# A change to a kernel

A Trainium2 kernel in raw Bass. Each change is traced through the code before it is run; then its result is given, and at the end why.

## The inputs

From the reference program:

~~~python
D_MODEL = 1024
BATCH = 1
SEQ = 512
DEPTH = 2
HEAD_DIM = 64
H_A = D_MODEL // HEAD_DIM
KV_A = 4
G_A = H_A // KV_A
WINDOW_A = 128
BLOCK_A = 128
H_B = D_MODEL // HEAD_DIM
DILATED_GROUPS = ((128, 1), (512, 4), (2048, 16))
N_GROUPS_B = len(DILATED_GROUPS)
BLOCK_B = 64
D_FF = -(-8 * D_MODEL // (3 * 256)) * 256
RMS_EPS = 1e-6
NEG = -1e30
DEPTH_2 = 1
CTX_LEN = 256
GRID_W = 64
H_M = 8
D_HM = 64
W_M = H_M * D_HM
H_R = 8
D_HR = 64
W_R = H_R * D_HR
MIX_W = W_M + W_R
W_LORA = 64
A_LORA = 64
G_LORA = 128
CONV_K = 3
CONV_CH = 2 * W_M + 3 * W_R
SECTION_WIDTHS = (W_M, W_M, W_R, W_R, W_R, W_M, W_M, 4 * H_M, W_LORA, W_LORA, A_LORA, G_LORA)
IN_COLS = sum(SECTION_WIDTHS)
SPLIT_POINTS = tuple(int(v) for v in np.cumsum(SECTION_WIDTHS)[:-1])
CHUNK = 64
N_GROUPS = 4
E_PER_GROUP = 8
N_EXPERTS = N_GROUPS * E_PER_GROUP
TOP_K_IN_GROUP = 2
D_EXPERT = 512
MOE_BLOCK = 256
ALPHA = (2.0 * DEPTH_2) ** 0.25
BETA = (8.0 * DEPTH_2) ** -0.25
DECAY_SCALE = math.exp(-0.5)
def setup_inputs(seed=0):
    out = dict(first_inputs(seed))
    for name, value in second_inputs(seed + 1).items():
        if name != "x":
            out[name + "_2"] = value
    return out
def setup_inputs(seed=0):
    import zlib
    import numpy as np
    out = dict(_drawn_inputs(seed))
    spreads = {}
    factors = {'norm_mix': 3.337,
     'sink_a': 21.344,
     'ctx_2': 3.955,
     'c_ctx_2': 3.542,
     'm_bias_i_2': 14.157,
     'm_bias_f_2': 2.698,
     'm_norm_w_2': 4.641,
     'r_kk_2': 138.409,
     'r_ka_2': 3.158,
     'r_norm_w_2': 4.119,
     'r_norm_b_2': 19.394,
     'ln2_b_2': 2.823,
     'rt_g_b_2': 19.681,
     'rt_e_b_2': 14.563}
    for name, (base, spread) in spreads.items():
        noise = np.random.default_rng([zlib.crc32(name.encode()), seed]).standard_normal(out[name].shape)
        drawn = base * np.exp(spread * noise) if base else spread * noise
        out[name] = jnp.asarray(drawn.astype(out[name].dtype))
    for name, factor in factors.items():
        out[name] = (out[name] * factor).astype(out[name].dtype)
    return out
~~~

## The kernel

This version passes the check below. Parts that the changes do not touch are left out, as marked.

~~~python
from contextlib import ExitStack
import numpy as np
import concourse.bass as bass
from concourse import mybir
F32 = mybir.dt.float32
F32R = mybir.dt.float32r
U32 = mybir.dt.uint32
ALU = mybir.AluOpType
ACT = mybir.ActivationFunctionType
AX = mybir.AxisListType
P = 128
D = 1024
# ... lines 13 to 15 left out
DH = 64
# ... lines 17 to 33 left out
        self.ring, self.stream, self.loaded, self.used, self.units = ring, stream, loaded, used, units
# ... lines 35 to 62 left out
    def feed(self, sp, units, ahead=RING, first=0, rounds=0, between=None):
# ... lines 64 to 91 left out
    pe.matmul(dst, a[0], b[0], start=start, stop=False)
    pe.matmul(dst, a[0], b[1], start=False, stop=False)
    return pe.matmul(dst, a[1], b[0], start=False, stop=stop)
class Core:
    def __init__(self, nc):
        self.nc, self.retired = nc, []
    def semaphores(self, name, names):
        fresh = [self.nc.alloc_semaphore(f"{name}_{n}") for n in names]
# ... lines 100 to 105 left out
    def __init__(self, ctx, nc, c, x, h, gain, name, columns=0, fresh=False):
        self.c, self.x, self.h, self.gain, self.columns, self.fresh = c, x, h, gain, columns, fresh
# ... lines 108 to 181 left out
def ffn_stage(nc, c, w, h, x, gain, name, next_gain=None, ahead=1, rows=()):
    with ExitStack() as ctx:
        def sb(n, shape, dt=F32):
            return ctx.enter_context(nc.sbuf_tensor(f"{name}_{n}", shape, dt))
# ... lines 186 to 306 left out
class ContextNorm:
# ... lines 308 to 310 left out
        self.c, self.src, self.parts, self.rows, self.scale, self.shift, self.kept = c, src, parts, rows, scale, shift, kept
# ... lines 312 to 355 left out
    def place(self, act):
        for k in range(DC):
            act.wait_ge(self.scaled, k + 1)
            act.activation(self.src[:, k, :], self.src[:, k, :], ACT.Identity, bias=self.shift(k), scale=self.scale(k)).then_inc(self.placed, 1)
            if k >= 1:
                self.high(act, k - 1)
        self.high(act, DC - 1)
# ... lines 363 to 365 left out
def out_stage(nc, c, w, o, parts, x, name, kept=None, context=None):
    BANKS = 7 if context else 8
    with ExitStack() as ctx:
        chunk_done, added, o_hi_ready, o_ready, x_back, squared, added_up, *more = c.semaphores(
            name, ("chunk_done", "added", "o_hi_ready", "o_ready", "x_back", "squared", "added_up") + (ContextNorm.NAMES if context else ()))
        sq = Squares(c, x, ctx.enter_context(nc.sbuf_tensor(f"{name}_squares", [P, 2, T], F32)), (squared, added_up))
# ... lines 372 to 542 left out
class Modulation:
    NAMES = ("cleared", "spread_ready", "pick_ready", "rows_turned", "strips_added", "mod_ready", "mod1_ready")
    def __init__(self, ctx, nc, c, w, cond, bias, mod, mod1):
        def sb(n, shape):
            return ctx.enter_context(nc.sbuf_tensor(f"ada_{n}", shape, F32))
# ... lines 548 to 550 left out
        self.spread, self.pick, self.rows = sb("spread", [P, DC, ADA_WIDE]), sb("pick", [P, ADA_WIDE]), sb("rows", [P, self.n_out * P])
    def use(self, semaphores):
        self.cleared, self.spread_ready, self.pick_ready, self.rows_turned, self.strips_added, self.mod_ready, self.mod1_ready = semaphores
# ... lines 554 to 571 left out
        rows = self.rows[:, :].rearrange("p (m q i) -> p q m i", q=ADA_TILES, i=ADA_WIDE)
# ... lines 573 to 591 left out
def attention_stage(nc, c, w, items, name, sink, project=None, modulation=None):
    N = len(items)
# ... lines 594 to 598 left out
    with ExitStack() as ctx:
        def sb(n, shape):
            return ctx.enter_context(nc.sbuf_tensor(f"{name}_{n}", shape, F32))
# ... lines 602 to 616 left out
        def S(i, half):
# ... lines 618 to 620 left out
        def chunks_after(i):
            if not project or i >= N:
                return []
            pair, j = i // in_pair + 1, i % in_pair
# ... lines 625 to 788 left out
def attention_a_items(q, k_, v, dist, o):
    items = []
    for m in range(DC):
        heads = [m // 4 * 8 + m % 4 + 4 * half for half in range(2)]
        kvs = [m // 4 * 2 + half for half in range(2)]
        rows = [slice(half * DH, (half + 1) * DH) for half in range(2)]
        for b in range(TT):
            first, last = max(0, b - 1), min(TT, b + 2)
# ... lines 797 to 807 left out
        rows = [slice(half * DH, (half + 1) * DH) for half in range(2)]
# ... lines 809 to 820 left out
class ProjectB:
# ... lines 822 to 824 left out
    def copy(self, eng, w, pair, j, done, copied):
# ... lines 826 to 830 left out
        src, dst, rstd = self.c.bank[7][:, :], self.qk[pair % 2][:, j, :], self.c.rstd[:, :]
        if j != 1:
            src, rstd = (v.rearrange("p (i r) -> p r i", r=4) for v in (src, rstd))
            dst = dst.rearrange("p (r i) -> p r i", r=4)
# ... lines 835 to 909 left out
DM = 512
MC = DM // P
NH = 8
CTX = 256
TA = CTX + T
TAT = TA // P
# ... lines 916 to 926 left out
E_GROUPS, E_EACH = 4, 8
# ... lines 928 to 936 left out
        self.c, self.x, self.kept, self.h, self.scale, self.shift, self.pads, self.loads = c, x, kept, h, scale, shift, pads, loads
        self.z, self.sq = room[:, 0:DC, :], room[:, DC:DC + 2, :]
        self.mean, self.floor, self.x_scale, self.z_scale = (room[:, DC + 2 + n, :] for n in range(4))
        self.gain = lambda k: c.cols[:, gain + k:gain + k + 1]
# ... lines 941 to 945 left out
        for to, of in self.loads:
# ... lines 947 to 1006 left out
ORDER = ([0, 1, 2, 3, 4, 5], [1, 0, 5, 4, 3, 2])
SIDE = (0, 32)
# ... lines 1009 to 1019 left out
class Gates:
# ... lines 1021 to 1026 left out
        g.bm, g.rows = self.b, (self.low, self.reset, self.m)
    def use(self, semaphores):
        (self.dve_step, self.neg_ready, self.exp_ready, self.ln_ready, self.pre_ready, self.post_ready, self.turned, self.cleared) = semaphores
    def vector(self, dve):
# ... lines 1031 to 1046 left out
        for side, rev in ((slice(0, 32), False), (slice(32, GR), True)):
# ... lines 1048 to 1059 left out
        for d in range(2):
            side = slice(SIDE[d], SIDE[d] + 8)
# ... lines 1062 to 1086 left out
def project_in_stage(nc, c, w, h, u, pads, entry, gates, constants):
# ... lines 1088 to 1109 left out
    with nc.Block() as block:
# ... lines 1111 to 1126 left out
        def _(pe):
            entry.tensor(pe)
            for n, (kind, m) in enumerate(items):
# ... lines 1130 to 1134 left out
                first = P // 2 if kind == "lf" else 0
# ... lines 1136 to 1158 left out
        def _(act):
# ... lines 1160 to 1167 left out
            for n, (kind, m) in enumerate(items):
# ... lines 1169 to 1187 left out
                elif kind in ("li", "lf"):
                    dst, b = (u.li, u.bias[0:64, 0:1]) if kind == "li" else (u.lf, u.bias[0:64, 1:2])
# ... lines 1190 to 1266 left out
def mlstm_stage(nc, c, u, g, hsum):
    with ExitStack() as ctx:
        def sb(n, shape):
            return ctx.enter_context(nc.sbuf_tensor(f"ml_{n}", shape, F32))
# ... lines 1271 to 1285 left out
        with nc.Block() as block:
# ... lines 1287 to 1356 left out
            def _(dve):
# ... lines 1358 to 1383 left out
                for n, (d, p, t) in enumerate(steps):
                    following = shown[shown.index(n) + 1] if n in shown[:-1] else None
                    if p < TAT - 1:
# ... lines 1387 to 1390 left out
                        dve.tensor_tensor(kw[:, n % 2, :].rearrange("p (h e) -> p h e", e=DH),
                                          ktm[:, t, :].rearrange("p (h e) -> p h e", e=DH),
                                          wts.unsqueeze(2).broadcast_to([P, NH, DH]), ALU.mult).then_inc(kw_ready, 1)
# ... lines 1394 to 1400 left out
                    if t >= 2:
                        for q in range(2):
# ... lines 1403 to 1417 left out
                            hs = hsum[:, t - 2, :].rearrange("p (m a e) -> p a m e", a=2, e=DH)[:, q, :, :]
                            dve.tensor_tensor(hs, hs, hout[:, i % 2, :, :], ALU.add).then_inc(h_added, 1)
                            dve.wait_ge(h_added, i + 1)
                    if p < TAT - 1:
                        dve.wait_ge(gain_done, n + 1)
                        dve.tensor_tensor(state[:, d, :, :], state[:, d, :, :],
                                          g.decay[:, d, :, t:t + 1].broadcast_to([P, MC, DH + 1]), ALU.mult).then_inc(state_step, 1)
                        dve.wait_ge(state_step, 2 * n + 3)
                        dve.tensor_tensor(state[:, d, :, :], state[:, d, :, :],
# ... lines 1427 to 1433 stand in the diff
        def sb(n, shape):
            return ctx.enter_context(nc.sbuf_tensor(f"rp_{n}", shape, F32))
        sg, rates = sb("sg", [P, TAT, 2, DM]), sb("rates", [P, DM + 2 * (P + 2)])
        rn = nc.alloc_sbuf_tensor_at("rp_rn", [P, TA], F32, offset=c.x_at)
        lw = u.lw, nc.alloc_sbuf_tensor_at("rp_lw1", [P, TA], F32, offset=c.x_at + 4 * (RB * (TA + TAT * (P + 1)) + 4))
        up = nc.alloc_sbuf_tensor_at("rp_up", [P, RB, TA], F32, offset=c.x_at)
        down = nc.alloc_sbuf_tensor_at("rp_down", [P, RB, TAT, P + 1], F32, offset=c.x_at + 4 * RB * TA)
        out = nc.alloc_sbuf_tensor_at("rp_out", [P, RB, TAT, 4, P], F32, offset=c.ring_at)
# ... lines 1442 to 1450 left out
        (z_done, sg_ready, kap_ready, sq_ready, square_summed, a_done, a_ready, grown_ready, safe_ready, root_ready, rn_ready, heads_ready,
         spread, kh_ready, kmod_ready, rk_ready, minus_ready, bonus_done, bonus_ready, g_done, g_ready, turned, v_copied, rates_loaded, summed,
         edges_ready, exp_ready, m_done, masks_loaded, one_ka_ready, gain_step, edge_ready, gain_ready, padded, lw_ready) = c.semaphores("rp", (
# ... lines 1454 to 1468 left out
        with nc.Block() as block:
            @block.sync
            def _(sp):
                sp.dma_start(rates[:, :], rates_of).then_inc(rates_loaded, 16)
                for to, of in mask_loads:
                    sp.dma_start(to, of).then_inc(masks_loaded, 16)
# ... lines 1475 to 1487 stand in the diff
                pool.tensor_copy(lw[1][64:P, :], lw[0][64:P, :]).then_inc(lw_ready, 1)
# ... lines 1489 to 1494 stand in the diff
                    j, d = n // 2, n % 2
                    if n == 0:
# ... lines 1497 to 1530 left out
                def bonus(m):
# ... lines 1532 to 1534 left out
                    else:
                        pe.wait_ge(bonus_ready, m - 1)
                    pe.matmul(c.bank[4 + m % 2][:, :], c.same[:, :], rk[:, m % 2, :], start=True, stop=True).then_inc(bonus_done, 1)
                def gate(m):
                    if m < 2:
                        pe.wait_ge(bonus_ready, m + 3)
                    else:
                        pe.wait_ge(g_ready, m - 1)
                    pe.matmul(c.bank[4 + m % 2][:, :], lowrank[:, 2, m * P:(m + 1) * P], u.lg[:, :], start=True, stop=True).then_inc(g_done, 1)
                def turn(t):
# ... lines 1545 to 1550 left out
                    mm.then_inc(turned, 1)
# ... lines 1552 to 1645 left out
            def _(dve):
# ... lines 1647 to 1664 left out
                def bonus(m):
                    dve.wait_ge(bonus_done, m + 1)
                    dve.tensor_tensor(r.bonus[:, m, :], c.bank[4 + m % 2][:, :], rv[:, m, CTX:TA], ALU.mult).then_inc(bonus_ready, 1)
                step = chain_of(dve, gain_step)
                def gain(d):
                    step(dve.tensor_tensor(f.gain[:, d, :, :], edges[:, d, 1, :, :], edges[:, d, 0, :, :], ALU.subtract))
                    pairs = list(zip(ORDER[d], ORDER[d][1:]))
                    for now, then in pairs:
                        add = dve.tensor_tensor(f.gain[:, d, :, now:now + 1], f.gain[:, d, :, now:now + 1], edges[:, d, 0, :, then:then + 1], ALU.add)
                        if (now, then) == pairs[-1]:
                            add.then_inc(edge_ready, 1)
                        else:
                            step(add)
                dve.memset(u.la[64:P, :], 0.0).then_inc(padded, 1)
                dve.tensor_scalar(one_ka[:, :], c.cols[:, COLS["r_ka"]:COLS["r_ka"] + MC], -1.0, 1.0, ALU.mult, ALU.add).then_inc(one_ka_ready, 1)
                dve.tensor_copy(heads.rearrange("p m (a q) -> p (m a) q", a=2), c.ident[:, 0:P:16].unsqueeze(2).broadcast_to([P, 2 * MC, DH])).then_inc(heads_ready, 1)
# ... lines 1681 to 1697 left out
                minus(3)
                bonus(2)
                bonus(3)
# ... lines 1701 to 1715 stand in the diff
    with ExitStack() as ctx:
        def sb(n, shape, dt=F32):
# ... lines 1718 to 1726 stand in the diff
        baseT = [base[d][:, :, :].rearrange("p h e -> p (h e)").rearrange("p (m t) -> p m t", t=P) for d in both]
        S, S2 = [sb(f"S{d}", [P, MC, DH]) for d in both], [sb(f"S2{d}", [P, MC, DH]) for d in both]
        sq, st = base[0][:, :, :].rearrange("p h e -> p (h e)"), sb("st", [P, TT, 4, NH])
        names = ("loaded0", "loaded1", "au_done", "filled", "x_started", "pair_done", "pair_masked", "xt_started", "q_done", "q_ready",
                 "xx_done", "x_ready", "diagonal_ready", "cleared", "tm_done", "tm_copied", "base_done", "base_ready", "u_done",
                 "u_ready", "y_done", "y_added", "gain_done", "s2_ready", "s_ready", "baseT_done", "baseT_ready")
        fresh = c.semaphores("rw", [f"{n}{d}" for n in names for d in both] + ["norm_step", "var_ready", "root_ready", "normed", "turned", "mixed",
                                                                               "x_taken"])
        loaded = fresh[0:2], fresh[2:4]
# ... lines 1736 to 1738 left out
        norm_step, var_ready, root_ready, normed, turned, mixed_ready, x_taken = fresh[2 * len(names):]
        QB, XB, XTB = c.bank[0], c.bank[1], c.bank[2:4]
        side = [c.bank[4:6], c.bank[6:8]]
        half = [slice(0, DH), slice(DH, P)]
        LAST = LEVELS - 1
        def tile(p, d):
# ... lines 1745 to 1750 stand in the diff
            return slice(4 * g, 4 * g + 4)
        def earlier_x(p, k, d, g):
            return SLOTS * ((LAST - 1) * p + k - 1) + 2 * g + d
        def source(d):
            return d
        def by_four(bank, at):
            return bank[:, at:at + 4 * DH].rearrange("p (h t) -> p h t", h=4)
        with nc.Block() as block:
            @block.sync
# ... lines 1760 to 1773 stand in the diff
                    if p >= 2:
                        pool.wait_ge(xx_done[d], step_no(p - 2, LAST, 1) + 1)
                        pool.wait_ge(diagonal_ready[d], 4 * (p - 1))
                    for y in (X, XT):
                        pool.tensor_copy(y[d][:, p % 2, :, :], masks.ident[:, :].unsqueeze(1).broadcast_to([P, NH, DH])).then_inc(filled[d], 1)
                def diagonal(p, d, g):
                    pool.wait_ge(x_ready[d], step_no(p, LAST - 1, g) + 1)
                    if p >= 1:
# ... lines 1782 to 1794 stand in the diff
                    if p + 2 < TAT:
                        for d in both:
                            pool.wait_ge(diagonal_ready[d], 4 * (p + 1))
                        for d in both:
                            fill(p + 2, d)
# ... lines 1800 to 1806 stand in the diff
                        pe.wait_ge(mixed_ready, MC)
# ... lines 1808 to 1815 stand in the diff
                        pe.wait_ge(x_started[d], 2 * (p + 1))
                    else:
                        pe.wait_ge(pair_masked[d], p * NH + 2 * m)
# ... lines 1819 to 1832 stand in the diff
                        pe.wait_ge(x_started[d], 2 * (p + 1))
                        pe.wait_ge(pair_masked[d], p * NH + 4 * g + 4)
# ... lines 1835 to 1838 left out
                    for e in range(4):
                        h = 4 * g + e
# ... lines 1841 to 1850 stand in the diff
                    pe.wait_ge(q_ready[d], n + 1)
                    if k == 1:
                        pe.wait_ge(xt_started[d], 4 * p + 2 * g + 2)
# ... lines 1854 to 1857 left out
                    for e in range(4):
                        h = 4 * g + e
                        x, xt = XB[:, e * DH:(e + 1) * DH], XTB[d][:, e * DH:(e + 1) * DH]
                        if k < LAST:
                            for b in both:
                                pe.matmul(xt[half[b]], Q[d][half[b], h, :], XT[d][half[b], p % 2, h, :], start=True, stop=True)
                            for b in both:
                                mm = pe.matmul(x[half[1 - b]], XT[d][half[b], p % 2, h, :], Q[d][half[b], h, :], start=True, stop=True)
                        else:
                            a = source(d)
                            mm = pe.matmul(xt[half[a]], Q[d][half[1 - a], h, :], XT[d][half[1 - a], p % 2, h, :], start=True, stop=True)
                    mm.then_inc(xx_done[d], 1)
                def turn(p, d):
# ... lines 1871 to 1877 stand in the diff
                    pairs_of_heads = [(m, [(a, half[a], slice((2 * m + a) * DH, (2 * m + a + 1) * DH)) for a in both]) for m in range(MC)]
                    if part == 0:
                        if p < TAT - 1:
                            pe.wait_ge(tm_copied[d], 2 * (p + 1))
                        else:
                            pe.wait_ge(pair_masked[d], TAT * NH)
                        pe.wait_ge(s_ready[d], p + 1)
                        for m, heads in pairs_of_heads:
# ... lines 1886 to 1896 stand in the diff
                                values(False)
                            else:
# ... lines 1899 to 1906 left out
                    elif part == 2:
# ... lines 1908 to 1910 left out
                        if p == 0:
                            pe.wait_ge(cleared[d], 1)
                        for h in range(NH):
                            for b in both:
                                mm = pe.matmul(side[d][h % 2][half[b], h // 2 * DH:(h // 2 + 1) * DH], full[d][:, h, half[b]], base[d][:, h, :],
                                               start=True, stop=True)
                        mm.then_inc(u_done[d], 1)
                    else:
                        pe.wait_ge(u_ready[d], 2 * p + 2)
                        if t >= 2:
                            for m, heads in pairs_of_heads:
# ... lines 1922 to 1934 stand in the diff
                                    state(True)
                                    mm = corrected(False)
# ... lines 1937 to 1948 left out
                def turn_hidden():
                    pe.wait_ge(normed, TT)
                    for m in range(MC):
                        for t in range(TT):
                            mm = pe.transpose(side[m // 2][m % 2][:, t * P:(t + 1) * P], hsum[:, t, m * P:(m + 1) * P], c.ident[:, :])
                        mm.then_inc(turned, 1)
# ... lines 1955 to 1992 left out
                        chain(TAT - 1, d, part)
            @block.vector
# ... lines 1995 to 2018 stand in the diff
                        dve.copy_predicated(X[d][:, p % 2, group(g), :], masks.level[:, d, k, :].unsqueeze(1).broadcast_to([P, 4, DH]),
                                            by_four(XB, 0)).then_inc(x_taken, 1)
                        dve.copy_predicated(XT[d][:, p % 2, group(g), :], masks.level[:, 1 - d, k, :].unsqueeze(1).broadcast_to([P, 4, DH]),
                                            by_four(XTB[d], 0)).then_inc(x_ready[d], 1)
                    else:
                        a = source(d)
                        if p >= 1:
                            dve.wait_ge(u_done[d], p)
                        dve.tensor_copy(full[d][half[a], group(g), half[1 - a]], by_four(XTB[d], 0)[half[a]]).then_inc(x_ready[d], 1)
                def finish(p, d):
# ... lines 2029 to 2031 left out
                    if t >= 2:
                        dve.wait_ge(y_done[d], sum(q >= 2 for q in ORDER[d][:p + 1]))
# ... lines 2034 to 2036 left out
                        else:
                            dve.wait_ge(y_added[1 - d], sum(q >= 2 for q in ORDER[1 - d][:ORDER[1 - d].index(t) + 1]))
                            dve.tensor_tensor(y, y, part, ALU.add).then_inc(y_added[d], 1)
                    if p < TAT - 1:
                        dve.tensor_tensor(S2[d][:, :, :], S[d][:, :, :], by_four(side[d][1], 0), ALU.add).then_inc(s2_ready[d], 1)
# ... lines 2042 to 2055 left out
                def scale_hidden(t):
# ... lines 2057 to 2059 left out
                    dve.tensor_tensor(x, x, st[:, t, 3, :].unsqueeze(2).broadcast_to([P, NH, DH]), ALU.mult).then_inc(normed, 1)
                def mix_hidden(m):
                    dve.wait_ge(turned, MC)
# ... lines 2063 to 2143 left out
class HeadNorm:
    NAMES = ("hn_heads_ready", "hn_summed", "hn_centered", "hn_squared", "hn_square_summed", "hn_var_ready", "hn_root_ready", "hn_rstd_ready",
             "hn_gain_ready", "hn_spread", "hn_shift_ready", "hn_scaled", "hn_gained", "hn_mixed_ready", "x_back")
    def __init__(self, ctx, nc, c, mixed, g, bonus):
        self.c, self.g, self.bonus = c, g, bonus
        self.y = [mixed[:, MC + m, :] for m in range(MC)]
        self.sq, self.gain = (ctx.enter_context(nc.sbuf_tensor(f"hn_{n}", [P, MC, T], F32)) for n in ("sq", "gain"))
        self.rstd = ctx.enter_context(nc.sbuf_tensor("hn_rstd", [P, T], F32))
# ... lines 2152 to 2233 left out
def route_stage(nc, c, w, o, x, kept, g, bonus, rows, hT, consts, loads, route, tokens):
    NR = E_GROUPS + EXPERTS
    rt, rt_bias, iota, earlier, pairs = consts
    with ExitStack() as ctx:
        def sb(n, shape, dt=F32):
            return ctx.enter_context(nc.sbuf_tensor(f"rt_{n}", shape, dt))
# ... lines 2240 to 2242 left out
        eg, sums, group = sb("eg", [P, TT, E_GROUPS]), sb("sums", [P, TT, 8]), sb("group", [P, TT])
# ... lines 2244 to 2259 left out
        before, total = counts[:, 0:TT * EXPERTS], counts[:, TT * EXPERTS:]
# ... lines 2261 to 2279 left out
                def tile(t, halves, first_k, last_k):
                    for k in range(first_k, last_k):
                        if k >= MC:
                            pe.wait_ge(head.mixed_ready, k - MC + 1)
                        unit = w.arrived(pe, 0, k // 2)
                        for half in halves:
                            b = k % 2 * D + half * T
                            mm = pe.matmul(c.bank[2 * t + half][:, :], o[:, k, t * P:(t + 1) * P], unit[:, b:b + T], start=(k == 0), stop=(k == DC - 1))
                        if t == TT - 1 and k % 2 == 1:
                            mm.then_inc(w.used, 1)
                    return mm
# ... lines 2291 to 2483 left out
def experts_stage(nc, c, w, route, tokens, pair_rows, rows_of, rows_loaded):
    ALL = U_EXPERT * EXPERTS
    base = w.at
    with ExitStack() as ctx:
        def sb(n, shape, dt=F32):
            return ctx.enter_context(nc.sbuf_tensor(f"ex_{n}", shape, dt))
        w_hi, w_lo = [sb(f"w_hi{i}", [P, UNIT], F32R) for i in range(RING)], [sb(f"w_lo{i}", [P, UNIT], F32R) for i in range(RING)]
        rows, results = route.tokens, sb("results", [P, 2, D])
# ... lines 2492 to 2499 left out
        blank, held, begun = sb("blank", [P, 1]), sb("held", [P, 2]), sb("begun", [P, 2])
        gathered, scattered = [gathered0, gathered1, gathered2, gathered3], [scattered0, scattered1]
        GATE, UP, DOWN, XT, HT = c.bank[0], c.bank[1], c.bank[2:4], c.wide[2], c.bank[6]
# ... lines 2503 to 2696 left out
def tail_stage(nc, c, route, pair_rows, rows, rows_loaded, out):
    with ExitStack() as ctx:
        def sb(n, shape):
            return ctx.enter_context(nc.sbuf_tensor(f"tail_{n}", shape, F32))
        both, x = sb("both", [P, TT, 2, D]), route.normed
# ... lines 2702 to 2704 left out
        loaded, (grown, scaled, summed, gated, added, placed, stored) = fresh[:TT], fresh[TT:]
        with nc.Block() as block:
# ... lines 2707 to 2716 left out
            def _(act):
                for t in range(TT):
                    act.mul(x[:, t, :], x[:, t, :], ALPHA).then_inc(grown, 1)
                for t in range(TT):
                    act.wait_ge(loaded[t], 16)
# ... lines 2722 to 2738 left out
def load_stage(nc, pairs, name):
    done = nc.alloc_semaphore(name)
    with nc.Block() as block:
        @block.sync
        def _(sp):
            for dst, src in pairs:
                sp.dma_start(dst, src).then_inc(done, 16)
# ... lines 2746 to 2748 left out
def second_block(nc, c, w, a, x, mod, mod1, mod_rows, ctx_parts, out, upto, dump):
    with ExitStack() as block_ctx:
        def sb(n, shape, dt=F32):
            return block_ctx.enter_context(nc.sbuf_tensor(n, shape, dt))
# ... lines 2753 to 2762 left out
        with ExitStack() as mixer_ctx:
            def sm(n, shape, dt=F32):
                return mixer_ctx.enter_context(nc.sbuf_tensor(n, shape, dt))
# ... lines 2766 to 2768 left out
            in_hi = nc.alloc_sbuf_tensor_at("in_hi", [P, DC, TA], F32R, offset=at_late)
            in_lo = nc.alloc_sbuf_tensor_at("in_lo", [P, lo_in_late, TA], F32R, offset=at_late + 4 * DC * TA)
            late = sm("late", [P, room_late])
            def view(first, count, wide):
                return late[:, first:first + count * wide].rearrange("p (k t) -> p k t", t=wide)
            hsum, mixed = view(0, TT, DM), view(0, DC, T)
# ... lines 2775 to 2787 stand in the diff
                        return m_ctx.enter_context(nc.sbuf_tensor(n, shape, dt))
                    raw = smm("gate_raw", [P, 2 * TA])
                    at_v1 = -(-nc.sbuf_base // 32) * 32
                    unit_hi = [nc.alloc_sbuf_tensor_at(f"in_unit_hi{i}", [P, UNIT], F32R, offset=at_v1 + i * 4 * UNIT) for i in range(2)]
                    u.v1 = smm("v1", [P, TAT, NH, DH + 1])
                    u.li, u.lf = raw[0:64, 0:TA], raw[0:64, TA:2 * TA]
                    with ExitStack() as p_ctx:
                        def sp_(n, shape, dt=F32):
                            return p_ctx.enter_context(nc.sbuf_tensor(n, shape, dt))
                        sp_("after_v1", [P, 2 * UNIT - TAT * NH * (DH + 1)])
                        room = u.conv[:, :, :].rearrange("p m t -> p (m t)")
# ... lines 2799 to 2804 left out
                        loads = [(in_hi[:, :, 0:CTX].bitcast(F32), ctx_parts[0]), (in_lo[:, :, 0:CTX].bitcast(F32), ctx_parts[1][:, 0:lo_in_late, :]),
# ... lines 2806 to 2826 left out
                masks, wide = Bag(), 2 * 4 * P + 2 * (LEVELS - 1) * DH + DH
                masks_at = (nc.sbuf_base + nc.sbuf_bytes_remaining - 4 * wide) // 32 * 32
                masks.pair = nc.alloc_sbuf_tensor_at("pair_mask", [P, 2, 4 * P], F32, offset=masks_at)
                masks.level = nc.alloc_sbuf_tensor_at("level_mask", [P, 2, LEVELS - 1, DH], U32, offset=masks_at + 4 * 2 * 4 * P)
# ... lines 2831 to 2837 stand in the diff
                return dump(mixed)
            rt, rt_bias = sm("rt", [P, DC, E_GROUPS + EXPERTS]), sm("rt_bias", [P, E_GROUPS + EXPERTS])
            iota, earlier, pairs = sm("iota", [P, P]), sm("earlier", [P, P]), sm("pairs", [P, 2, TT, 2])
            hT, rows = late[:, 8192:8192 + 2 * D].rearrange("p (i k t) -> p i k t", i=2, t=P), Bag()
            rows.gate, rows.scale1, rows.shift1, rows.scale2, rows.shift2 = [sm(f"row_{n}", [P, D])[:, :] for n in ("g1", "ln1_g", "ln1_b", "sc2", "sh2")]
            loads = [(rows.gate, mod_rows[GATE1].partition_broadcast(P)), (rows.scale1, a["ln_rows"][0].partition_broadcast(P)),
# ... lines 2844 to 2847 left out
        rows, rows_loaded = Bag(), nc.alloc_semaphore("tail_rows_loaded")
        rows.gate, rows.scale, rows.shift = [sb(f"tail_row_{n}", [P, D])[:, :] for n in ("g2", "ln2_g", "ln2_b")]
# ... lines 2850 to 2866 left out
def first_block(nc, c, w, a, x, mod, mod1, mod_rows, ctx_parts, upto, dump):
    with ExitStack() as first:
        h = tuple(first.enter_context(nc.sbuf_tensor(n, [P, DC, T], F32R)) for n in ("h_hi", "h_lo"))
        w.hi = [first.enter_context(nc.sbuf_tensor(f"unit_hi{i}", [P, UNIT], F32R)) for i in range(2)]
        c.rstd, c.squares = (first.enter_context(nc.sbuf_tensor(n, [P, T], F32)) for n in ("rstd", "squares"))
        c.rstd_columns = first.enter_context(nc.sbuf_tensor("rstd_columns", [P, 2, TT], F32))
        with ExitStack() as layer:
            def sl(n, shape):
                return layer.enter_context(nc.sbuf_tensor(n, shape, F32))
# ... lines 2876 to 2890 left out
        rows = [(mod_rows[n].rearrange("(k p) -> p k", p=P), source[:, part * DC:(part + 1) * DC, 0])
                for n, source, part in ((GATE1, mod, 2), (SHIFT2, mod, 3), (SCALE2, mod1, 4), (GATE2, mod, 5))]
# ... lines 2893 to 2895 left out
        with ExitStack() as layer:
            def sl(n, shape, dt=F32):
                return layer.enter_context(nc.sbuf_tensor(n, shape, dt))
# ... lines 2899 to 2912 left out
def program(nc, a, out, upto=99, dump=None):
    with ExitStack() as ctx:
        def sb(n, shape, dt=F32):
            return ctx.enter_context(nc.sbuf_tensor(n, shape, dt))
# ... lines 2917 to 2923 left out
        c.wide = [ctx.enter_context(nc.psum_tensor(f"wide{i}", [P, 1024], F32)) for i in range(4)]
        c.bank = [c.wide[i // 2][:, i % 2 * 512:(i % 2 + 1) * 512] for i in range(8)]
        c.ident = sb("ident", [P, P])
        c.ones = sb("ones", [P, P])
        c.cols = sb("cols", [P, N_COLS])
        c.x_at = -(-nc.sbuf_base // 32) * 32
        x = sb("x", [P, DC, T])
        units = a["weights"].shape[0]
        w = Weights(ring, a["weights"], [nc.alloc_semaphore(f"loaded{i}") for i in range(RING)],
                    nc.alloc_semaphore("used"), nc.alloc_semaphore("unit_hi_ready"), nc.alloc_semaphore("unit_lo_ready"), units)
# ... lines 2934 to 2945 left out
        mod_rows = nc.dram_tensor("mod_rows", [4, D], F32, kind="Internal").ap()
        ctx_parts = [nc.dram_tensor(n, [P, DC, CTX], F32, kind="Internal").ap() for n in ("normed_ctx_hi", "normed_ctx_lo")]
# ... lines 2948 to 2976 left out
        for half in range(2):
# ... lines 2978 to 3016 left out
def mixer_constants():
    pair = np.zeros((P, 8, P), np.float32)
# ... lines 3019 to 3023 left out
    before = [i[:, None] < i[None, :], i[:, None] > i[None, :]]
# ... lines 3025 to 3092 left out
~~~

## The check

Each version is built for the chip and then run in the instruction-level simulator with its race detector on. The run must end, and the outputs must be finite and agree with the reference within bounds. A version can fail by a data race, a semaphore race, a deadlock, NaN or inf, wrong values, a read of memory that it has not written, or a refusal by the build. The simulator fills memory that was never written with NaN and refuses most reads of bytes that still belong to an earlier tile.

## Change 1, to the kernel above

~~~diff
--- before.py
+++ after.py
@@ -1427,7 +1427,7 @@
                                           GAIN[n % 2][:, 0:MC * (DH + 1)].rearrange("p (m e) -> p m e", e=DH + 1),
                                           ALU.add).then_inc(state_step, 1)
 LEVELS = 7
-def rwkv_prepare_stage(nc, c, u, r, f, rates_of, mask_loads):
+def rwkv_prepare_stage(nc, c, u, r, f, rates_of, mask_loads, ident, begun):
     N = 2 * MC
     RB = 2
     with ExitStack() as ctx:
@@ -1475,13 +1475,12 @@
                 for i, (m, d) in enumerate(order):
                     sp.wait_ge(m_done, i + 1)
                     first = ORDER[d][0]
-                    if m == MC - 1:
-                        sp.dma_start(f.scratch[d, first, :, m], out[:, d, first, :, :]).then_inc(f.first_stored[d], 16)
-                        if first > 0:
-                            sp.dma_start(f.scratch[d, 0:first, :, m].rearrange("t p a x -> p t a x"), out[:, d, 0:first, :, :]).then_inc(f.stored[d], 16)
-                        sp.dma_start(f.scratch[d, first + 1:TAT, :, m].rearrange("t p a x -> p t a x"), out[:, d, first + 1:TAT, :, :]).then_inc(f.stored[d], 16)
-                    else:
-                        sp.dma_start(f.scratch[d, :, :, m].rearrange("t p a x -> p t a x"), out[:, d, :, :, :]).then_inc(f.stored[d], 16)
+                    if i == 0:
+                        sp.wait_ge(g_done, MC)
+                    sp.dma_start(f.first[d][:, m, :, :], out[:, d, first, :, :]).then_inc(f.first_here[d], 16)
+                    if first > 0:
+                        sp.dma_start(f.scratch[d, 0:first, :, m].rearrange("t p a x -> p t a x"), out[:, d, 0:first, :, :]).then_inc(f.stored[d], 16)
+                    sp.dma_start(f.scratch[d, first + 1:TAT, :, m].rearrange("t p a x -> p t a x"), out[:, d, first + 1:TAT, :, :]).then_inc(f.stored[d], 16)
                 sp.wait_ge(masks_loaded, 16 * len(mask_loads))
             @block.gpsimd
             def _(pool):
@@ -1489,6 +1488,11 @@
                 pool.memset(lw[1][0:64, :], 1.0).then_inc(lw_ready, 1)
                 pool.wait_ge(lw_ready, 1)
                 pool.memset(lw[0][64:P, :], 1.0).then_inc(lw_ready, 1)
+                pool.wait_ge(masks_loaded, 16 * len(mask_loads))
+                pool.wait_ge(turned, TAT)
+                pool.wait_ge(bonus_ready, MC)
+                for y in begun:
+                    pool.tensor_copy(y, ident.unsqueeze(1).broadcast_to([P, 2 * MC, DH]))
             @block.tensor
             def _(pe):
                 def z(n):
@@ -1701,15 +1705,18 @@
                 dve.wait_ge(minus_ready, MC)
                 for i, (m, d) in enumerate(order):
                     x = out[:, i % RB, :, :, :]
+                    if i == N - 1:
+                        dve.wait_ge(edges_ready, N - 1)
+                        gain(0)
                     dve.wait_ge(exp_ready, i + 1)
                     if i >= RB:
-                        dve.wait_ge(f.stored[i % RB], 16 * (i // RB))
+                        dve.wait_ge(f.stored[i % RB], 16 * (i // RB) * (1 + (ORDER[i % RB][0] > 0)))
+                        dve.wait_ge(f.first_here[i % RB], 16 * (i // RB))
                     dve.tensor_tensor(x[:, :, 1, :], tiles(rr[:, m, :]), down[:, i % RB, :, own[d]], ALU.mult)
                     dve.tensor_tensor(x[:, :, 0, :], tiles(r.kh[:, m, :]), down[:, i % RB, :, other[d]], ALU.mult)
                     dve.tensor_tensor(x[:, :, 2, :], tiles(r.a[:, m, :]), tiles(up[:, i % RB, :]), ALU.mult)
                     dve.tensor_tensor(x[:, :, 3, :], tiles(r.kmod[:, m, :]), tiles(up[:, i % RB, :]), ALU.mult).then_inc(m_done, 1)
                 dve.wait_ge(edges_ready, N)
-                gain(0)
                 gain(1)
 SLOTS = 4
 def rwkv_stage(nc, c, r, f, masks, hsum, mixed, mo, room):
@@ -1718,9 +1725,15 @@
             return ctx.enter_context(nc.sbuf_tensor(f"rw_{n}", shape, dt))
         both = range(2)
         G = [nc.alloc_sbuf_tensor_at("rw_G0", [P, 2, NH, 4 * P], F32, offset=room.ring_at), sb("G1", [P, 2, NH, 4 * P])]
-        F = [nc.alloc_sbuf_tensor_at("rw_F0", [P, 2, MC, 4, P], F32, offset=room.x_at), sb("F1", [P, 2, MC, 4, P])]
-        X, XT = [sb(f"X{d}", [P, 2, NH, DH]) for d in both], [sb(f"XT{d}", [P, 2, NH, DH]) for d in both]
-        full = [sb(f"full{d}", [P, NH, P]) for d in both]
+        F0 = nc.alloc_sbuf_tensor_at("rw_F0", [P, 2, MC, 4, P], F32, offset=room.x_at)
+        XT1, full0, F1 = sb("XT1", [P, 2, NH, DH]), sb("full0", [P, NH, P]), sb("F1", [P, MC, 4, P])
+        X, XT = [f.X0, f.X1], [f.XT0, XT1]
+        sb("x_and_first_factors", [P, 3 * 2 * NH * DH + MC * 4 * P])
+        full = [full0, sb("full1", [P, NH, P])]
+        def F(p, d):
+            if p == 0:
+                return f.first[d]
+            return F0[:, p % 2, :, :, :] if d == 0 else (f.first[1], F1)[p % 2]
         Q = [sb(f"Q{d}", [P, NH, DH]) for d in both]
         tm = [sb(f"tm{d}", [P, 2, DM]) for d in both]
         base, U = [sb(f"base{d}", [P, NH, DH]) for d in both], [sb(f"U{d}", [P, NH, DH]) for d in both]
@@ -1745,6 +1758,8 @@
             return ORDER[d][p]
         def place(h):
             return h % 2 * 4 + h // 2
+        def filled_by(p, d):
+            return 2 * p + 2 * d
         def step_no(p, k, g):
             return 2 * (LAST * p + k - 1) + g
         def group(g):
@@ -1760,14 +1775,13 @@
             def _(sp):
                 for p in range(TAT):
                     for d in both:
-                        if p >= 2:
+                        if p == 0:
+                            continue
+                        if p >= 2 + (d == 0):
                             sp.wait_ge(gain_done[d], p - 1)
-                        if p == 0:
-                            sp.wait_ge(f.stored[d], 16 * (MC - 1))
-                            sp.wait_ge(f.first_stored[d], 16)
-                        else:
-                            sp.wait_ge(f.stored[d], 16 * (MC + (ORDER[d][0] > 0)))
-                        sp.dma_start(F[d][:, p % 2, :, :, :], f.scratch[d, tile(p, d)]).then_inc(loaded[p % 2][d], 16)
+                        if p == 1:
+                            sp.wait_ge(f.stored[d], 16 * MC * (1 + (ORDER[d][0] > 0)))
+                        sp.dma_start(F(p, d)[:, :, :, :] if d else F0[:, p % 2, :, :, :], f.scratch[d, tile(p, d)]).then_inc(loaded[p % 2][d], 16)
             @block.gpsimd
             def _(pool):
                 def fill(p, d):
@@ -1782,13 +1796,16 @@
                         pool.wait_ge(u_done[d], p)
                     for b in both:
                         pool.tensor_copy(full[d][half[b], group(g), half[b]], XT[d][half[b], p % 2, group(g), :]).then_inc(diagonal_ready[d], 1)
+                pool.tensor_copy(XT[1][:, 0, :, :], masks.ident[:, :].unsqueeze(1).broadcast_to([P, NH, DH])).then_inc(filled[1], 2)
+                pool.wait_ge(filled[1], filled_by(0, 1))
                 for d in both:
-                    fill(0, d)
+                    pool.memset(full[d][half[1 - source(d)], :, half[source(d)]], 0.0).then_inc(cleared[d], 1)
+                    pool.wait_ge(cleared[d], 1)
                 for d in both:
                     fill(1, d)
                 for p in range(TAT):
                     for d in both:
-                        pool.wait_ge(filled[d], 2 * min(p + 2, TAT))
+                        pool.wait_ge(filled[d], filled_by(min(p + 1, TAT - 1), d))
                     for g in range(2):
                         for d in both:
                             diagonal(p, d, g)
@@ -1800,7 +1817,10 @@
             @block.tensor
             def _(pe):
                 def starts(p, d):
-                    pe.wait_ge(loaded[p % 2][d], 16 * (p // 2 + 1))
+                    if p == 0:
+                        pe.wait_ge(f.first_here[d], 16 * MC)
+                    else:
+                        pe.wait_ge(loaded[p % 2][d], 16 * ((p + 1) // 2))
                     if p >= 2:
                         pe.wait_ge(s_ready[d], p)
                     elif p == 1:
@@ -1808,8 +1828,8 @@
                     for h in range(NH):
                         rows, m = half[h % 2], h // 2
                         for b in both:
-                            mm = pe.matmul(side[d][h % 2][half[1 - b], m * DH:(m + 1) * DH], F[d][rows, p % 2, m, 0, half[b]],
-                                           F[d][rows, p % 2, m, 2, half[b]], start=True, stop=True)
+                            mm = pe.matmul(side[d][h % 2][half[1 - b], m * DH:(m + 1) * DH], F(p, d)[rows, m, 0, half[b]],
+                                           F(p, d)[rows, m, 2, half[b]], start=True, stop=True)
                     mm.then_inc(au_done[d], 1)
                 def pairs(p, d, m):
                     if m == 0:
@@ -1819,14 +1839,14 @@
                     for h in (2 * m, 2 * m + 1):
                         rows = half[h % 2]
                         for b in both:
-                            pe.matmul(side[d][h % 2][half[1 - b], 0:P], F[d][rows, p % 2, m, 2, half[b]], F[d][rows, p % 2, m, 0, :], start=True, stop=True)
+                            pe.matmul(side[d][h % 2][half[1 - b], 0:P], F(p, d)[rows, m, 2, half[b]], F(p, d)[rows, m, 0, :], start=True, stop=True)
                     for h in (2 * m, 2 * m + 1):
                         rows = half[h % 2]
-                        pe.matmul(side[d][h % 2][:, P:2 * P], F[d][rows, p % 2, m, 2, :], F[d][rows, p % 2, m, 1, :], start=True, stop=True)
+                        pe.matmul(side[d][h % 2][:, P:2 * P], F(p, d)[rows, m, 2, :], F(p, d)[rows, m, 1, :], start=True, stop=True)
                     for h in (2 * m, 2 * m + 1):
                         rows = half[h % 2]
-                        ar = F[d][rows, p % 2, m, 0:2, :].rearrange("p a t -> p (a t)")
-                        pe.matmul(side[d][h % 2][:, 2 * P:4 * P], F[d][rows, p % 2, m, 3, :], ar, start=True, stop=True).then_inc(pair_done[d], 1)
+                        ar = F(p, d)[rows, m, 0:2, :].rearrange("p a t -> p (a t)")
+                        pe.matmul(side[d][h % 2][:, 2 * P:4 * P], F(p, d)[rows, m, 3, :], ar, start=True, stop=True).then_inc(pair_done[d], 1)
                 def q_step(p, k, d, g):
                     n = step_no(p, k, g)
                     if k == 1:
@@ -1841,10 +1861,10 @@
                         dst = QB[:, e * DH:(e + 1) * DH]
                         if k < LAST:
                             for b in both:
-                                mm = pe.matmul(dst[half[b]], G[d][half[1 - b], p % 2, h, half[b]], X[d][half[1 - b], p % 2, h, :], start=True, stop=True)
+                                mm = pe.matmul(dst[half[b]], G[1 - p % 2][half[1 - b], d, h, half[b]], X[d][half[1 - b], p % 2, h, :], start=True, stop=True)
                         else:
                             a = source(d)
-                            mm = pe.matmul(dst[half[1 - a]], G[d][half[1 - a], p % 2, h, half[1 - a]], X[d][half[1 - a], p % 2, h, :], start=True, stop=True)
+                            mm = pe.matmul(dst[half[1 - a]], G[1 - p % 2][half[1 - a], d, h, half[1 - a]], X[d][half[1 - a], p % 2, h, :], start=True, stop=True)
                     mm.then_inc(q_done[d], 1)
                 def xx_step(p, k, d, g):
                     n = step_no(p, k, g)
@@ -1871,7 +1891,7 @@
                     pe.wait_ge(pair_masked[d], min(p + 2, TAT) * NH)
                     for a in both:
                         for m in range(MC):
-                            mm = pe.transpose(side[d][a][:, m * P:(m + 1) * P], F[d][:, p % 2, m, 2 + a, :], c.ident[:, :])
+                            mm = pe.transpose(side[d][a][:, m * P:(m + 1) * P], F(p, d)[:, m, 2 + a, :], c.ident[:, :])
                         mm.then_inc(tm_done[d], 1)
                 def chain(p, d, part):
                     t = tile(p, d)
@@ -1886,11 +1906,11 @@
                             ts = slice(m * P, (m + 1) * P)
                             def state(first):
                                 for a, rows, hs in heads:
-                                    mm = pe.matmul(side[d][0][rows, ts], S[d][rows, m, :], F[d][rows, p % 2, m, 0, :], start=first, stop=not first)
+                                    mm = pe.matmul(side[d][0][rows, ts], S[d][rows, m, :], F(p, d)[rows, m, 0, :], start=first, stop=not first)
                                 return mm
                             def values(first):
                                 for a, rows, hs in heads:
-                                    mm = pe.matmul(side[d][0][rows, ts], r.vtm[:, t, hs], G[d][:, p % 2, 2 * m + a, 2 * P:3 * P], start=first, stop=not first)
+                                    mm = pe.matmul(side[d][0][rows, ts], r.vtm[:, t, hs], G[1 - p % 2][:, d, 2 * m + a, 2 * P:3 * P], start=first, stop=not first)
                                 return mm
                             if m % 2 == 0:
                                 state(True)
@@ -1922,13 +1942,13 @@
                                 ts = slice(m * P, (m + 1) * P)
                                 def state(first):
                                     for a, rows, hs in heads:
-                                        mm = pe.matmul(side[d][0][rows, ts], S[d][rows, m, :], F[d][rows, p % 2, m, 1, :], start=first, stop=not first)
+                                        mm = pe.matmul(side[d][0][rows, ts], S[d][rows, m, :], F(p, d)[rows, m, 1, :], start=first, stop=not first)
                                     return mm
                                 def corrected(first):
                                     for a, rows, hs in heads:
-                                        pe.matmul(side[d][0][rows, ts], r.vtm[:, t, hs], G[d][:, p % 2, 2 * m + a, 3 * P:4 * P], start=first, stop=False)
+                                        pe.matmul(side[d][0][rows, ts], r.vtm[:, t, hs], G[1 - p % 2][:, d, 2 * m + a, 3 * P:4 * P], start=first, stop=False)
                                     for a, rows, hs in heads:
-                                        mm = pe.matmul(side[d][0][rows, ts], U[d][:, place(2 * m + a), :], G[d][:, p % 2, 2 * m + a, P:2 * P],
+                                        mm = pe.matmul(side[d][0][rows, ts], U[d][:, place(2 * m + a), :], G[1 - p % 2][:, d, 2 * m + a, P:2 * P],
                                                        start=False, stop=not first)
                                     return mm
                                 if m % 2 == 0:
@@ -1995,24 +2015,30 @@
             def _(dve):
                 for d in both:
                     dve.memset(S[d][:, :, :], 0.0).then_inc(s_ready[d], 1)
-                    dve.memset(full[d][half[1 - source(d)], :, half[source(d)]], 0.0).then_inc(cleared[d], 1)
                 def start_x(p, d):
                     dve.wait_ge(au_done[d], p + 1)
-                    dve.wait_ge(filled[d], 2 * p + 2)
+                    if p > 0:
+                        dve.wait_ge(filled[d], filled_by(p, d))
                     for a in both:
                         dve.copy_predicated(X[d][:, p % 2, a:NH:2, :], masks.level[:, d, 0, :].unsqueeze(1).broadcast_to([P, MC, DH]),
                                             by_four(side[d][a], 0)).then_inc(x_started[d], 1)
                 def mask_pairs(p, d, m):
+                    if p == 1 and m == 0 and d == 0:
+                        for e in both:
+                            dve.wait_ge(f.stored[e], 16 * MC * (1 + (ORDER[e][0] > 0)))
+                            dve.wait_ge(f.first_here[e], 16 * MC)
                     for h in (2 * m, 2 * m + 1):
                         dve.wait_ge(pair_done[d], p * NH + h + 1)
-                        dve.tensor_tensor(G[d][:, p % 2, h, :], side[d][h % 2], masks.pair[:, d, :], ALU.mult).then_inc(pair_masked[d], 1)
+                        dve.tensor_tensor(G[1 - p % 2][:, d, h, :], side[d][h % 2], masks.pair[:, d, :], ALU.mult).then_inc(pair_masked[d], 1)
                     if m % 2 == 1:
                         g = m // 2
                         dve.wait_ge(pair_masked[d], p * NH + 4 * g + 4)
+                        if p == 0 and d == 1 and g == 0:
+                            dve.wait_ge(filled[1], filled_by(0, 1))
                         for b in both:
                             dve.copy_predicated(XT[d][half[b], p % 2, group(g), :],
                                                 masks.level[half[1 - b], 1 - d, 0, :].unsqueeze(1).broadcast_to([DH, 4, DH]),
-                                                G[d][half[1 - b], p % 2, group(g), half[b]]).then_inc(xt_started[d], 1)
+                                                G[1 - p % 2][half[1 - b], d, group(g), half[b]]).then_inc(xt_started[d], 1)
                 def grow(p, k, d, g):
                     dve.wait_ge(xx_done[d], step_no(p, k, g) + 1)
                     if k < LAST:
@@ -2775,13 +2801,17 @@
             u, r, f, g = Bag(), Bag(), Bag(), Bag()
             u.mo, r.g, r.bonus, r.vtm = sm("mo", [P, MC, T]), view(4096, MC, T), view(6144, MC, T), view(8192, TAT, DM)
             f.gain = sm("state_gain", [P, 2, MC, TAT])
-            f.stored, f.first_stored = [[nc.alloc_semaphore(f"factors_{n}{d}") for d in range(2)] for n in ("stored", "first")]
+            f.stored, f.first_here = [[nc.alloc_semaphore(f"factors_{n}{d}") for d in range(2)] for n in ("stored", "first")]
+            f.first = [late[:, 2048:4096].rearrange("p (m a t) -> p m a t", m=MC, a=4)]
             f.scratch = nc.dram_tensor("factors", [2, TAT, P, MC, 4, P], F32, kind="Internal").ap()
             with ExitStack() as in_ctx:
                 def si(n, shape, dt=F32):
                     return in_ctx.enter_context(nc.sbuf_tensor(n, shape, dt))
+                conv_at = -(-nc.sbuf_base // 32) * 32
                 u.conv = si("conv", [P, CONV_CHUNKS, TA])
+                gates_at = -(-nc.sbuf_base // 32) * 32
                 u.lw, u.la, u.lg = si("lw", [P, TA]), si("la", [P, TA]), si("lg", [P, T])
+                f.first.append(nc.alloc_sbuf_tensor_at("first_factors", [P, MC, 4, P], F32, offset=gates_at))
                 u.bias = si("gate_bias", [64, 2])
                 with ExitStack() as m_ctx:
                     def smm(n, shape, dt=F32):
@@ -2831,7 +2861,9 @@
                 masks.ident = nc.alloc_sbuf_tensor_at("half_ident", [P, DH], F32, offset=masks_at + 4 * (wide - DH))
                 masks.loads = [(masks.ident[:, :], a["half_ident"]), (masks.level[:, :, :, :], a["level_mask"]), (masks.pair[:, :, :], a["pair_mask"])]
                 r.a, r.kh, r.kmod = u.conv[:, 0:MC, :], u.conv[:, MC:2 * MC, :], u.conv[:, 3 * MC:4 * MC, :]
-                rwkv_prepare_stage(nc, c, u, r, f, a["rates"], masks.loads)
+                f.X0, f.X1, f.XT0 = [nc.alloc_sbuf_tensor_at(n, [P, 2, NH, DH], F32, offset=conv_at + 4 * (4 * MC * TA + i * 2 * NH * DH))
+                                     for i, n in enumerate(("rw_X0", "rw_X1", "rw_XT0"))]
+                rwkv_prepare_stage(nc, c, u, r, f, a["rates"], masks.loads, masks.ident[:, :], [y[:, 0, :, :] for y in (f.X0, f.X1, f.XT0)])
             with ExitStack() as r_ctx:
                 rwkv_stage(nc, c, r, f, masks, hsum, mixed, u.mo, c)
             if upto == 8:
~~~

### Trace

1. Hunks in order.
- `rwkv_prepare_stage` gains `ident, begun`.
- Prepare sync: the first tile goes by DMA into `f.first[d][:, m]` on `first_here`, the rest to scratch on `stored`; new wait `g_done >= MC`.
- Prepare pool: three waits, then three copies of `ident` into `begun`.
- Prepare DVE: `gain(0)` moves before i = 7; new waits on `stored` and `first_here`.
- `rwkv_stage` allocation: `F0`, `XT1`, `full0`, `F1`, placeholder, `full1`; function `F(p, d)`.
- `filled_by(p, d) = 2p + 2d`.
- Sync loads skip p = 0; `gain_done` and `stored` waits change.
- Pool: `fill(0, d)` becomes one `XT[1]` copy with `then_inc(filled[1], 2)`; the `full` memsets move here.
- PE: `starts` waits change; F and G are reindexed, G as `G[1 - p % 2][:, d]`.
- DVE: memset removed; waits in `start_x` and `mask_pairs`.
- `second_block`: `f.first[0] = late[:, 2048:4096]`, `f.first[1]` at `gates_at`, X0/X1/XT0 inside `conv`.

2. Store counts (MC = 4, N = 8, TAT = 6; order taken as m = i // 2, d = i % 2, as `i % RB` implies). ORDER[0][0] = 0 gives one `stored` DMA per m, total 64; ORDER[1][0] = 1 gives two, total 128. The DVE wait at i = 2 is stored[0] >= 16, at i = 3 stored[1] >= 32, at i = 7 stored[1] >= 96 and first_here[1] >= 48. Can a later DMA fill these counts? The next DMAs of side d wait `m_done >= i + 1`, which follows the DVE wait, so each value is the full count issued so far. The final 64 and 128 are totals.

3. `gain(0)` at `edges_ready >= 7`. With d = i % 2 the seventh increment is i = 6, the last of d = 0, so all of `edges[:, 0]` is written. The producer of `edges_ready` and the consumer of `edge_ready` are left out; both gains still precede the end of the DVE stream.

4. `f.first[1]` covers 2048 floats from `gates_at`: `lw` 768, `la` 768, `lg` 512, exactly 2048. Are those still read when the DMA lands? The last `lg` read is `gate(3)`, closed by `sp.wait_ge(g_done, MC)` at i = 0. `lw` and `la` feed PE matmuls in left-out lines; `m_done` follows `minus_ready >= MC` and `exp_ready`, and matmuls complete in program order, as the Trainium skill, page TensorE: Matmul & The Clock Gate, states. The place of `z` in that order is not printed.

5. `f.first[0]` is `late` 2048..4095: above `hsum = view(0, TT, DM)` (0..2047), below `r.g` (4096). It equals `mixed[:, MC:DC]`, where y is stored. First y written: d = 0 reaches t >= 2 at p = 2, d = 1 (order 1, 0, 5) also at p = 2. Reads of `f.first[0]` end in `chain(0, 0)`, which precedes finish(2) through `y_done`. The overlap is sequential.

6. X0, X1, XT0 sit at `conv_at + 4 * (3072*4 + i*1024)`: floats 12288..15359 of `conv`, chunks 16..19, the fifth MC-wide section, which holds `rv`. Its readers are `turn` (PE) and `bonus` (DVE); the pool waits `turned >= TAT` and `bonus_ready >= MC`, and `masks_loaded` full for `ident`. The three copies write disjoint tiles, shape [P, 8, 64] on both sides. They carry no increment. The passing code already hands `r.vtm`, `f.gain` and the masks across the block end with no wait in `rwkv_stage`, so the block boundary is the ordering there; how it treats an uncounted pool copy is not printed.

7. Layout in `rwkv_stage`, whose base is `conv_at` once `in_ctx` closes: G1 2*8*512 = 8192 floats, XT1 1024, full0 1024, F1 2048, sum 12288, exactly the X0 offset. The placeholder is 3072 + 2048 = 5120, ending at 17408; `conv` is 20*768 = 15360, then `first_factors` 2048, ending at 17408. The reserve matches. Old total of G1, F1, X, XT, full: 8192 + 4096 + 4096 + 2048 = 18432; new: 17408 + 1024 = 18432. No growth.

8. `filled`. d = 0: fill(1) gives 2, fill(p) gives 2p = filled_by(p, 0). d = 1: copy gives 2, fill(1) gives 4, so 2p + 2. Pool loop at p = 5 waits filled_by(5, d) = 10 and 12, both reached. Could 2 on filled[1] be met by fill(1, 1)? The pool waits `filled[1] >= 2` before issuing it. `XT[1]` slot 0 is first touched by DVE after the wait at p = 0, d = 1, g = 0. At p = 0, `X[0]`, `X[1]`, `XT[0]` slot 0 are written under the same handles in step 6.

9. Moved memsets. `full` is SBUF, partitions 0 or 64, legal for the pool. The DVE copy writes `full[half[a], .., half[1 - a]]`, the opposite block; diagonal copies write other blocks after `cleared`. PE still waits `cleared[d]` at p = 0.

10. `loaded`. Slot 1 is loaded at p = 1, 3, 5, slot 0 at p = 2, 4. The wait `16*((p+1)//2)` gives 16, 16, 32, 32, 48 for p = 1..5, matching. Scratch reads follow the total `stored` wait at p = 1. Overwrites: d = 1, p = 2 writes `f.first[1]` after gain_done[1] >= 1, the chain of p = 0. d = 0, p = 2 writes `F0` slot 0, unread in this stage, so no wait is owed; p = 3 waits gain_done[0] >= 2. F1 lies over `r.kmod`, read by the previous block only.

11. G reindexing. p even uses `G1`, p odd uses `rw_G0` at `ring_at`, where `out` of the prepare stage lies and its DMAs may still read. First write to `rw_G0` is mask_pairs(1, 0, 0), which waits all four totals. Does mask_pairs(1, 1, ·) come earlier? The call order is left out; the `both` loops run d = 0 first. Reuse of slot (parity, d) is still p against p + 2, and writer and readers use the same index, so the old waits hold. `G1` at p = 0 overlies conv chunks 0..10, which no in-flight DMA touches: those read `out` and write `late`, `gates_at` and DRAM.

12. `starts(0, d)` waits first_here[d] >= 64, the total. The Trainium skill, page DMA: Bandwidth & Descriptors, says only the full count means landed; all four are counted.

13. Weighing. Every count agrees, the aliases add to the byte, and no printed line leaves an access open. The points resting on unprinted lines include the `lw`/`la` readers and the uncounted pool copies. The riskiest new access is the DVE write into `rw_G0` over `out`, closed by the `f.stored[e]` and `f.first_here[e]` waits in `mask_pairs`. A pass is forecast, with a data race as the likeliest alternative.

Verdict before the run: it passes the check (chance of passing: 66 in 100).

### Result

The version passed the check.

## Why change 1 passed

A near version read memory that it had not written, or went out of bounds:

~~~text
RuntimeError: Attempt to read data for sbuf tensor rw_X0 (id: 139) accessed memory that's potentially conflicting with
  - conv (line 2810, 
~~~

From that version to this one:

~~~diff
--- before.py
+++ after.py
@@ -1728,7 +1728,6 @@
         F0 = nc.alloc_sbuf_tensor_at("rw_F0", [P, 2, MC, 4, P], F32, offset=room.x_at)
         XT1, full0, F1 = sb("XT1", [P, 2, NH, DH]), sb("full0", [P, NH, P]), sb("F1", [P, MC, 4, P])
-        X = [sb(f"X{d}", [P, 2, NH, DH]) for d in both]
-        XT = [sb("XT0", [P, 2, NH, DH]), XT1]
-        sb("first_factors_here", [P, MC, 4, P])
+        X, XT = [f.X0, f.X1], [f.XT0, XT1]
+        sb("x_and_first_factors", [P, 3 * 2 * NH * DH + MC * 4 * P])
         full = [full0, sb("full1", [P, NH, P])]
         def F(p, d):
@@ -2809,4 +2808,5 @@
                 def si(n, shape, dt=F32):
                     return in_ctx.enter_context(nc.sbuf_tensor(n, shape, dt))
+                conv_at = -(-nc.sbuf_base // 32) * 32
                 u.conv = si("conv", [P, CONV_CHUNKS, TA])
                 gates_at = -(-nc.sbuf_base // 32) * 32
@@ -2862,7 +2862,7 @@
                 masks.loads = [(masks.ident[:, :], a["half_ident"]), (masks.level[:, :, :, :], a["level_mask"]), (masks.pair[:, :, :], a["pair_mask"])]
                 r.a, r.kh, r.kmod = u.conv[:, 0:MC, :], u.conv[:, MC:2 * MC, :], u.conv[:, 3 * MC:4 * MC, :]
-                late_conv = u.conv[:, 4 * MC:5 * MC, :].rearrange("p m t -> p (m t)").rearrange("p (y h e) -> p y h e", h=2 * MC, e=DH)
-                f.begun = [late_conv[:, n, :, :] for n in (0, 2, 4)]
-                rwkv_prepare_stage(nc, c, u, r, f, a["rates"], masks.loads, masks.ident[:, :], f.begun)
+                f.X0, f.X1, f.XT0 = [nc.alloc_sbuf_tensor_at(n, [P, 2, NH, DH], F32, offset=conv_at + 4 * (4 * MC * TA + i * 2 * NH * DH))
+                                     for i, n in enumerate(("rw_X0", "rw_X1", "rw_XT0"))]
+                rwkv_prepare_stage(nc, c, u, r, f, a["rates"], masks.loads, masks.ident[:, :], [y[:, 0, :, :] for y in (f.X0, f.X1, f.XT0)])
             with ExitStack() as r_ctx:
                 rwkv_stage(nc, c, r, f, masks, hsum, mixed, u.mo, c)
~~~

The change removes `fill(0, d)`, so slot 0 of `X[0]`, `X[1]` and `XT[0]` gets its identity only from `pool.tensor_copy(y, ident...)` in the prepare stage. It holds because `f.X0, f.X1, f.XT0` are allocated before that stage, passed in as `begun`, and reused by `X, XT = [f.X0, f.X1], [f.XT0, XT1]`. Writer and reader therefore use one tensor. The placeholder `x_and_first_factors` (3072 + 2048 = 5120 floats) keeps later tiles off those bytes.

The near version wrote through `late_conv`, a view of `u.conv`, at floats 12288, 13312 and 14336 (slices 0, 2, 4 of 512 floats). It then allocated fresh `sb(f"X{d}", ...)` tiles after 8192 + 1024 + 1024 + 2048 = 12288 floats. The addresses agree, but the bytes had been written as `conv`. `copy_predicated` in `start_x` writes only masked elements, so the rest stayed `conv`'s. The message names `rw_X0` and `conv` but no instruction; the refused read is likely the `q_step` matmul at p = 0.

The deciding rule is stated under "The check", and the message shows it applied: the simulator refuses most reads of bytes that still belong to an earlier tile. The earlier kernel was protected by `fill(0, d)`, which wrote under the reader's name. By the address count the near version's data would likely be right on a chip; not run.

The trace in hindsight. Step 8 decided it: slot 0 is "written under the same handles in step 6", the very point on which the near version failed. Step 13 ranked the write into `rw_G0` above it; no run shown tests that wait. The sums of step 7 (12288, 17408, 18432) and the semaphore counts of steps 2, 8 and 10 recount correctly.

Left-out lines or a guess carried step 2 (the contents of `order`), step 3 (`edges_ready` producer), step 4 (`lw` and `la` readers), step 5 (where y lands), step 6 (`rv` in chunks 16..19, the block end), step 7 (base at `conv_at`) and step 11 (call order). The pass shows the simulator accepts these, including the pool copies without an increment; on the chip they are not run.

To carry over. When an initial fill moves into an earlier stage, check that it writes through the same tensor handle that the later stage reads, not through a view of an older tile at the same address, and that a placeholder of the right size reserves those bytes.
